# A change to a kernel

A Trainium2 kernel in Tile. Each change is traced through the code before it is run; then its result is given, and at the end why.

## The inputs

From the reference program:

~~~python
D_MODEL = 1024
BATCH = 1
SEQ = 1024
DEPTH = 1
MEM_LEN = 256
ROPE_THETA = 10000.0
EPS = 1e-6
Q_BLOCK = 128
DSA_HEADS = 8
DSA_HEAD_DIM = 64
IDX_HEADS = 8
IDX_DIM = 64
TOPK_MAX = 256
MLA_HEADS = 8
MLA_NOPE = 64
MLA_ROPE = 32
MLA_QK = MLA_NOPE + MLA_ROPE
MLA_V = 64
MLA_Q_RANK = 256
MLA_KV_RANK = 128
MEM_HEADS = 4
MEM_HEAD_DIM = 64
N_GROUPS = 4
EXPERTS_PER_GROUP = 4
N_EXPERTS = N_GROUPS * EXPERTS_PER_GROUP
TOPK_IN_GROUP = 2
D_EXPERT = 256
DSA_WIDTH = DSA_HEADS * DSA_HEAD_DIM
MLA_WIDTH = MLA_HEADS * MLA_V
IN_SIZES = (DSA_WIDTH, DSA_HEAD_DIM, DSA_HEAD_DIM, IDX_HEADS * IDX_DIM, IDX_DIM, IDX_HEADS,
            MLA_Q_RANK, MLA_KV_RANK, MLA_ROPE, D_MODEL, D_MODEL)
IN_OFFSETS = tuple(int(v) for v in np.cumsum(IN_SIZES)[:-1])
N_IN = int(sum(IN_SIZES))
kernel_name = 'hybrid_dsa_mla_hmoe_block'
~~~

The reference program's inputs, by name, type and shape:

~~~text
x: float32 [1, 1024, 1024]
mem: float32 [1, 256, 1024]
positions: int32 [1, 1024]
attn_norm_g: float32 [1, 1024]
w_in: float32 [1, 1024, 3688]
dsa_q_norm_g: float32 [1, 64]
dsa_k_norm_g: float32 [1, 64]
mla_cq_norm_g: float32 [1, 256]
mla_ckv_norm_g: float32 [1, 128]
mla_w_uq: float32 [1, 256, 768]
mla_w_ukv: float32 [1, 128, 1024]
mla_q_norm_g: float32 [1, 96]
mla_k_norm_g: float32 [1, 96]
w_branch_dsa: float32 [1, 512, 1024]
w_branch_mla: float32 [1, 512, 1024]
w_out: float32 [1, 1024, 1024]
mem_x_norm_g: float32 [1, 1024]
mem_norm_g: float32 [1, 1024]
mem_w_q: float32 [1, 1024, 256]
mem_w_kv: float32 [1, 1024, 512]
mem_q_norm_g: float32 [1, 64]
mem_k_norm_g: float32 [1, 64]
mem_w_o: float32 [1, 256, 1024]
moe_norm_g: float32 [1, 1024]
moe_w_group: float32 [1, 1024, 4]
moe_w_expert: float32 [1, 1024, 16]
moe_expert_bias: float32 [1, 16]
moe_w_gate: float32 [1, 16, 1024, 256]
moe_w_up: float32 [1, 16, 1024, 256]
moe_w_down: float32 [1, 16, 256, 1024]
~~~

## The kernel

This version passes the check below. Parts that the changes do not touch are left out, as marked.

~~~python
import math
from contextlib import ExitStack, nullcontext
from itertools import islice
import concourse.bass as bass
import concourse.tile as tile
from concourse import mybir
from concourse.bass import ds
F32 = mybir.dt.float32
F32R = mybir.dt.float32r
BF16 = mybir.dt.bfloat16
I32 = mybir.dt.int32
AF = mybir.ActivationFunctionType
OP = mybir.AluOpType
AX = mybir.AxisListType
PSUM = bass.MemoryType.PSUM
DRAM = bass.MemoryType.DRAM
S, D, T, KD = 1024, 1024, 8, 8
EPS = 1e-6
NEG = -float(2.0 ** 100)
NE = 16
EXP = 1280
ORDER_ = (0, 1, 15, 2, 8, 3, 9, 4, 10, 5, 11, 6, 12, 7, 13, 14)
LEAD_AT = 4
EARLY = 4
# ... lines 25 to 31 stand in the diff
        V, G = nc.vector, nc.gpsimd
        til = lambda sh, nm, dt=F32: rt.tile(sh, dt, name=nm)
        self.til = til
        self.lg = til([128, T, 20], "lg")
        self.bias = K.row('moe_expert_bias', 0, 16, "e_bias", rt)
        self.iot = til([128, 16], "iot_f")
        ioti = til([128, 16], "iot_i", I32)
        G.iota(ioti, pattern=[[1, 16]], base=0, channel_multiplier=0)
# ... lines 40 to 42 left out
        G.iota(toki, pattern=[[128, T]], base=-S, channel_multiplier=1)
        G.tensor_copy(rows[:, :, D + 3], toki)
        G.memset(rows[:, :, D + 4:ROW], 0.0)
# ... lines 46 to 49 left out
        self.U = til([128, 128], "U", BF16)
        G.tensor_scalar(self.U, K.tri, 0.0, None, op0=OP.is_lt)
        self.onesb = til([128, 128], "onesb", BF16)
        G.memset(self.onesb, 1.0)
        self.base = til([128, T + 1, 16], "base")
        G.tensor_scalar(self.base[:, 0], self.iot, float(EXP), None, op0=OP.mult)
        self.lift = til([128, 16], "lift")
        G.tensor_copy(self.lift, self.base[:, 0])
# ... lines 58 to 60 left out
    def step(self, t):
        for a, b in self.GROUPS:
# ... lines 63 to 67 left out
    def pump(self, n):
        while self.todo and n and not self.hold:
            n -= 1
            r = next(self.todo[0], 1)
            if r == 1:
                self.todo.pop(0)
            self.hold = r == 2 and n < 10 ** 5
    def group(self, t0, t1):
        K, til0 = self.K, self.til
        nc = K.nc
# ... lines 78 to 86 stand in the diff
        mx, m2 = til([128, n], "mx"), til([128, n], "m2")
        eq = til([128, n, 4], "eq")
        def first_max(src, o):
            V.tensor_reduce(mx, src, AX.X, OP.max)
            yield
            V.tensor_tensor(eq, src, bc(mx), op=OP.is_equal)
            yield
            V.tensor_mul(eq, eq, w4)
            yield
            V.tensor_reduce(m2, eq, AX.X, OP.max)
            yield
            V.tensor_tensor(o, eq, bc(m2), op=OP.is_equal)
            yield
        both = til([128, n, 2, 16], "both")
        A.activation(both[:, :, 0, :], l16, AF.Exp, scale=-1.0)
        og = til([128, n, 4], "og")
        yield from first_max(l4, og)
# ... lines 104 to 107 left out
        yield
        V.reciprocal(both[:, :, 0, :], both[:, :, 0, :])
        yield
        V.tensor_add(both[:, :, 1, :], both[:, :, 0, :], self.bias[:, None, :].to_broadcast([128, n, 16]))
        yield
        pr = til([128, n, 2, 4, 4], "pr")
        ab = til([128, n, 2, 4], "ab")
        for z in (1, 0):
            V.tensor_mul(pr[:, :, z], both[:, :, z].rearrange("p t (g j) -> p t g j", g=4), og[:, :, :, None].to_broadcast([128, n, 4, 4]))
            yield
        for z in (1, 0):
            V.tensor_reduce(ab[:, :, z], pr[:, :, z].rearrange("p t g j -> p t j g"), AX.X, OP.add)
            yield
# ... lines 121 to 123 left out
        for z in range(2):
            yield from first_max(bg, o[:, :, z])
            if z == 0:
                V.scalar_tensor_tensor(bg, o[:, :, 0], -3.0e38, bg, op0=OP.mult, op1=OP.add)
            V.tensor_mul(oc[:, :, z].rearrange("p t (g j) -> p t g j", g=4), og[:, :, :, None].to_broadcast([128, n, 4, 4]), o[:, :, z][:, :, None, :].to_broadcast([128, n, 4, 4]))
            yield
        sel = til([128, n, 16], "sel", BF16)
        V.tensor_add(sel, oc[:, :, 0], oc[:, :, 1])
        selr = sel.rearrange("p t e -> p (t e)")
# ... lines 133 to 140 stand in the diff
        yield
        V.tensor_reduce(a_, tmp4, AX.X, OP.add)
        yield
        pg, den = til([128, n], "pg"), til([128, n], "den")
        V.tensor_reduce(pg, dg, AX.X, OP.add)
        yield
        V.tensor_reduce(den, a_, AX.X, OP.add)
        yield
        V.tensor_mul(den, den, pg)
        V.tensor_mul(tmp1, oc[:, :, 0], self.iot[:, None, :].to_broadcast([128, n, 16]))
        yield
        V.reciprocal(den, den)
        V.tensor_reduce(self.rows[:, t0:t1, D + 2], tmp1, AX.X, OP.add)
        yield
# ... lines 155 to 163 stand in the diff
        V.tensor_reduce(pc, tmp, AX.X, OP.add)
        yield
        self.last_ix = V.tensor_copy(ix, pc)
        yield
        for t in range(n):
            for z in range(2):
                q = nc.gpsimd.indirect_dma_start(out=K.d_xs[:], out_offset=bass.IndirectOffsetOnAxis(ap=ix[:, t, z:z + 1], axis=0), in_=self.rows[:, t0 + t], in_offset=None)
                for p in self.puts:
                    K.tc.declare_no_dep(q.ins, p.ins, reason="other rows of the table")
# ... lines 173 to 180 stand in the diff
            V.tensor_tensor(self.base[:, t1], self.base[:, t1], self.lift, op=OP.max)
    def lead(self):
        V, til = self.K.nc.vector, self.til
        key, m, num = til([128, 16], "lkey"), til([128, 1], "lmx"), til([128, 16], "lnum")
        own, e = til([128, 2, 16], "lown"), til([128, 2], "le")
        V.tensor_sub(key, self.base[:, LEAD_AT], self.base[:, 0])
        V.scalar_tensor_tensor(key, key, 16.0, self.w16, op0=OP.mult, op1=OP.add)
# ... lines 188 to 198 left out
    def places(self, lp):
        nc = self.K.nc
        V, G = nc.vector, nc.gpsimd
        til = lambda sh, nm, dt=F32: lp.tile(sh, dt, name=nm)
        key, cnt = til([128, 16], "key"), self.til([128, 16], "cnt")
        V.tensor_sub(cnt, self.base[:, T], self.base[:, 0])
        V.scalar_tensor_tensor(key, cnt, 16.0, self.w16, op0=OP.mult, op1=OP.add)
        V.tensor_scalar(key[:, 0:1], key[:, 0:1], 131072.0, None, op0=OP.add)
        V.scalar_tensor_tensor(key, self.shift, 65536.0, key, op0=OP.mult, op1=OP.add)
        gt, oh, ex = (til([128, 16, 16], nm) for nm in ("gt", "oh", "ex"))
        rank, v, nb = til([128, 16], "rank"), til([1, 2, 16], "ex_s"), self.nb
        V.tensor_tensor(gt, key[:, None, :].to_broadcast([128, 16, 16]), key[:, :, None].to_broadcast([128, 16, 16]), op=OP.is_gt)
        V.tensor_reduce(rank, gt, AX.X, OP.add)
        V.tensor_tensor(oh, rank[:, None, :].to_broadcast([128, 16, 16]), self.iot[:, :, None].to_broadcast([128, 16, 16]), op=OP.is_equal)
        V.tensor_mul(ex, oh, self.iot[:, None, :].to_broadcast([128, 16, 16]))
# ... lines 214 to 216 left out
        V.tensor_mul(ex[0:1], oh[0:1], cnt[0:1, None, :].to_broadcast([1, 16, 16]))
# ... lines 218 to 224 left out
        V.tensor_scalar(cbi, cbi, 7, None, op0=OP.logical_shift_right)
        V.tensor_copy(cb, cbi)
        V.tensor_sub(cb, cb, room[:, 1])
        V.tensor_tensor(v[:, 1], v[:, 1], room[:, 0], op=OP.is_gt)
        V.tensor_mul(cb, cb, v[:, 1])
        V.tensor_copy(nb[:, 32:48], cb)
        V.tensor_reduce(cb[:, 0:1], cb, AX.X, OP.add)
# ... lines 232 to 238 stand in the diff
        V, A, G = nc.vector, nc.scalar, nc.gpsimd
        g = mc.tile([128, 2, KD], F32, name="g_cols")
        for i, nm in enumerate(('mem_x_norm_g', 'moe_norm_g')):
            nc.sync.dma_start(g[:, i], I[nm][0].rearrange("(k p) -> p k", p=128))
        u.wq = []
        for k0 in range(0, KD, 2):
            raw = K.wraw.tile([128, 512], F32, name="wr")
            hi, lo = wq.tile([128, 512], F32R, name="mwh", bufs=4), wq.tile([128, 512], F32R, name="mwl", bufs=4)
            for i in range(2):
                h, k = slice(i * 256, i * 256 + 256), k0 + i
                nc.sync.dma_start(raw[:, h], I['mem_w_q'][0, k * 128:(k + 1) * 128, :])
                K.split_g(hi[:, h], lo[:, h], raw[:, h], g[:, 0, k:k + 1])
                u.wq.append((hi[:, h], lo[:, h]))
        raw = K.wraw.tile([128, 512], F32, name="wr")
        wr = raw[:, 0:160].rearrange("p (k n) -> p k n", k=KD)
        nc.sync.dma_start(wr[:, :, 0:4], I['moe_w_group'][0].rearrange("(k p) n -> p k n", p=128))
        nc.sync.dma_start(wr[:, :, 4:20], I['moe_w_expert'][0].rearrange("(k p) n -> p k n", p=128))
        V.tensor_mul(wr, wr, g[:, 1, :, None].to_broadcast([128, KD, 20]))
        u.wr = mc.tile([128, KD, 40], F32R, name="w_router")
        K.split(u.wr[:, :, 0:20], u.wr[:, :, 20:40], wr)
        u.two = mc.tile([40, 20], F32, name="two")
# ... lines 260 to 266 stand in the diff
        u.kst = mc.tile([128, 2, 2, 256], F32R, name="mkst2")
        nc.sync.dma_start(u.kst.bitcast(F32), K.d_memk.bitcast(F32))
        u.half = mc.tile([128, 2], F32, name="half1")
        G.memset(u.half, 0.0)
        for e in range(2):
            G.memset(u.half[64 * e:64 * e + 64, e:e + 1], 1.0)
        u.ap = cl.enter_context(K.tc.tile_pool(name="ma", bufs=2))
        u.junk = lambda: u.ap.tile([128, 2, 256], F32, name="mq_sq", bufs=1)
# ... lines 275 to 283 stand in the diff
        if i % 2 == 1 and 0 <= i - 1 < T:
            u.A((i - 1) // 2)
        if i in (3, 4):
            u.om_router(i % 2)
        u.route.pump(3)
    def om_router(u, j):
        K, nc = u.K, u.K.nc
        ps = K.acc()[:, 0:20]
        for h in range(2):
            q = K.tp()
            raw = K.wraw.tile([128, 512], F32, name="wr")
            nc.sync.dma_start(raw, K.I['mem_w_o'][0, j * 128:j * 128 + 128, h * 512:h * 512 + 512])
            for i in range(4):
                nc.tensor.transpose(q[:, i * 128:i * 128 + 128], raw[:, i * 128:i * 128 + 128], K.ident)
            t = u.junk().rearrange("p a b -> p (a b)")
            nc.scalar.activation(t, q, AF.Copy)
# ... lines 300 to 302 left out
    def A(u, p):
        K, nc = u.K, u.K.nc
        xT = u.quarter(p)
        ms = u.d['ms', p] = u.ap.tile([128, 2], F32, name="mms")
        for i in range(2):
            t = 2 * p + i
            nc.scalar.activation(u.ap.tile([128, D], BF16, name="mjunk", bufs=1), u.x[:, t, 0:D], AF.Square, scale=1.0 / 32, accum_out=ms[:, i:i + 1])
# ... lines 310 to 316 left out
    def B(u, p):
        K, nc, V = u.K, u.K.nc, u.K.nc.vector
        xT = u.d.pop(('xT', p))
        ps = K.acc().rearrange("p (j s) -> p j s", j=2)
        for j in range(2):
            c = slice(j * 128, j * 128 + 128)
# ... lines 323 to 327 left out
        for k in range(KD):
            for i in range(2):
                nc.tensor.matmul(r, u.wr[:, k], xT[i][:, k], start=k + i == 0, stop=k + i == KD)
        rs = u.ap.tile([40, 256], F32, name="mr", bufs=1)
        nc.scalar.activation(rs, r, AF.Copy)
        u.d['r', p] = rs
        sq = u.junk()
        nc.scalar.activation(sq, ps, AF.Square, scale=0.125)
# ... lines 336 to 340 left out
        V.tensor_scalar(e, u.d.pop(('ms', p)), EPS, EPS, op0=OP.add, op1=OP.mult)
        v, sc = u.ap.tile([128, 8], F32, name="mmv"), u.ap.tile([128, 8], F32, name="msc")
        V.tensor_tensor(v.rearrange("p (i h) -> p i h", i=2), q.rearrange("p (i h) -> p i h", i=2), e[:, :, None].to_broadcast([128, 2, 4]), op=OP.add)
        y = K.rsqrt(v, (128, 8), eps=False)
# ... lines 345 to 347 left out
    def C(u, t):
        K, nc, V = u.K, u.K.nc, u.K.nc.vector
# ... lines 350 to 352 left out
        s_ = slice(i * 128, i * 128 + 128)
        sp = K.sps().rearrange("p a (b k) -> p (a b) k", b=2)
        for h in range(4):
            j, r = h % 2, slice(64 * (h // 2), 64 * (h // 2) + 64)
            kh, kl = u.kst[r, 0, j], u.kst[r, 1, j]
            K.mm3(sp[:, h], (hi[r, j, s_], lo[r, j, s_]), (kh, kl), True, True)
        mx, rs = u.ap.tile([128, 4], F32, name="mmx"), u.ap.tile([128, 4], F32, name="mrs")
        V.tensor_reduce(mx, sp, AX.X, OP.max)
        V.scalar_tensor_tensor(mx, mx, -1.0, sc, op0=OP.mult, op1=OP.mult)
        P = Pst[:, i]
# ... lines 363 to 369 stand in the diff
            p, rs = t // 2, u.d.pop(('r', t // 2))
            ps = K.acc()[:, 0:40]
            for i in range(2):
                nc.tensor.matmul(ps[:, 20 * i:20 * i + 20], rs[:, i * 128:i * 128 + 128], u.two, start=True, stop=True)
            nc.scalar.activation(u.route.lg[:, 2 * p:2 * p + 2, :], ps.rearrange("p (t n) -> p t n", t=2), AF.Copy)
        _, _, _, Pst, Tst = u.d['q', t // 2]
        P, PT = Pst[:, t % 2], Tst[:, t % 2]
        for j in range(2):
            q = K.tp()
            for e in range(2):
                for kb in range(2):
                    o = (2 * e + kb) * 128
                    nc.tensor.transpose(q[:, o:o + 128], P[:, 2 * e + j, kb * 128:kb * 128 + 128], K.ident)
# ... lines 383 to 385 left out
            else:
                nc.scalar.activation(PT[:, j], q, AF.Copy)
    def E(u, t):
        K, nc, V = u.K, u.K.nc, u.K.nc.vector
        tk = lambda t: slice(t * 128, (t + 1) * 128)
        if t == 0:
            u.wo = K.wcols(K.I['mem_w_o'][0], 2, (0, 1024))
        PT = u.d['q', t // 2][4][:, t % 2]
        o = K.acc()[:, 0:256]
        for j in range(2):
# ... lines 396 to 402 stand in the diff
            for j in range(2):
# ... lines 404 to 422 stand in the diff
        om = u.d.pop(('om', t))
        for j in range(2):
            K.mm3(ps, (om[:, 0, j * 128:j * 128 + 128], om[:, 1, j * 128:j * 128 + 128]), (u.wor[:, j, 0], u.wor[:, j, 1]), j == 0, j == 1)
        lg, y = u.route.lg[:, t], u.d.pop(('y', t))
        nc.vector.tensor_add(lg, lg, ps)
        nc.vector.tensor_scalar(lg, lg, y, None, op0=OP.mult)
        u.route.step(t)
class Hybrid:
    def __init__(self, ctx, tc, I, out, dbg=None, upto=99):
        self.ctx, self.tc, self.nc, self.I, self.out = ctx, tc, tc.nc, I, out
        self.dbg, self.upto = dbg, upto
    def dump(self, name, ap):
        if self.dbg is not None and name in self.dbg:
            self.nc.sync.dma_start(self.dbg[name], ap)
    def row(self, name, off, n, tname, pool=None):
        t = (pool or self.cst).tile([128, n], F32, name=tname)
        src = self.I[name]
        self.nc.sync.dma_start(t, bass.AP(tensor=src.tensor, offset=src.offset + off, ap=[[0, 128], [1, n]]))
        return t
    def split(self, hi, lo, src):
        self.nc.scalar.activation(hi, src, AF.Copy)
        self.nc.vector.tensor_sub(lo, src, hi.bitcast(F32))
    def split_pool(self, hi, lo, src):
        self.nc.scalar.activation(hi, src, AF.Copy)
        self.nc.gpsimd.tensor_sub(lo, src, hi.bitcast(F32))
    def split_g(self, hi, lo, src, g):
        self.nc.scalar.activation(hi, src, AF.Copy, scale=g)
        self.nc.vector.scalar_tensor_tensor(lo, src, g, hi.bitcast(F32), op0=OP.mult, op1=OP.subtract)
    def mm3(self, out, a, b, start, stop):
        mm = self.nc.tensor.matmul
# ... lines 453 to 461 stand in the diff
        return y
    def wpiece(self, srcs, width, pool=None, g=None, dve=False):
        wraw, wp = pool or (self.wraw, self.wp)
        raw = wraw.tile([128, 512], F32, name="wr")
        for ap, o in srcs:
            self.nc.sync.dma_start(raw[:, o:o + ap.shape[-1]], ap)
        hi = wp.tile([128, 512], F32R, name="wh")
        lo = wp.tile([128, 512], F32R, name="wl")
        if g is not None:
            self.split_g(hi[:, :width], lo[:, :width], raw[:, :width], g)
        else:
            (self.split if dve else self.split_pool)(hi[:, :width], lo[:, :width], raw[:, :width])
# ... lines 474 to 485 left out
    def rope_to(self, out, x, C, Sn, H, half, t1, t2, n_out_bcast=False):
        nc = self.nc
        nc.vector.tensor_mul(t1, x, C)
        nc.vector.tensor_mul(t2[:, :, 0:half], x[:, :, half:2 * half], Sn[:, :, 0:half])
        nc.vector.tensor_mul(t2[:, :, half:2 * half], x[:, :, 0:half], Sn[:, :, half:2 * half])
        nc.vector.tensor_add(out, t1, t2)
    def rms_rows(self, xt, grow, xn, hi, lo):
        nc = self.nc
        ss = self.sm.tile([128, 1], F32, name="ss1")
        nc.scalar.activation(xn, xt, AF.Square, scale=1.0 / 32, accum_out=ss)
        rs = self.rsqrt(ss, (128, 1))
        nc.vector.scalar_tensor_tensor(xn, xt, rs, grow, op0=OP.mult, op1=OP.mult)
        if hi is not None:
            self.transpose_rows(xn, hi, lo)
    def transpose_rows(self, xn, hi, lo):
        for h in range(2):
            p = self.tp().rearrange("p (a b) -> p a b", a=4)
            for i in range(4):
                k = 4 * h + i
                self.nc.tensor.transpose(p[:, i, :], xn[:, k * 128:(k + 1) * 128], self.ident)
            self.split(hi[:, 4 * h:4 * h + 4], lo[:, 4 * h:4 * h + 4], p)
    def build(self):
        tc, nc, ctx = self.tc, self.nc, self.ctx
        self.cst = ctx.enter_context(tc.tile_pool(name="cst", bufs=1))
        self.sm = ctx.enter_context(tc.tile_pool(name="sm", bufs=4))
# ... lines 511 to 535 left out
    def consts(self):
# ... lines 537 to 539 left out
        nc.gpsimd.iota(jp, pattern=[[1, 128]], base=0, channel_multiplier=-1)
# ... lines 541 to 552 left out
    def tables(self, pool):
        nc, I = self.nc, self.I
        G = nc.gpsimd
        pi = pool.tile([128, T], I32, name="pos_i")
        p = I['positions']
        nc.sync.dma_start(pi, bass.AP(tensor=p.tensor, offset=p.offset, ap=[[1, 128], [128, T]]))
        inv = self.row('inv_freq', 0, 32, "inv", pool)
        gq = self.row('dsa_q_norm_g', 0, 64, "g_q", pool)
        nc.vector.tensor_scalar_mul(gq, gq, -0.125)
        gk = self.row('dsa_k_norm_g', 0, 64, "g_k", pool)
        mq = self.row('mla_q_norm_g', 64, 32, "g_mq", pool)
        mk = self.row('mla_k_norm_g', 64, 32, "g_mk", pool)
# ... lines 565 to 568 left out
        nc.vector.tensor_mul(ang, pf[:, :, None].to_broadcast([128, T, 32]), inv[:, None, :].to_broadcast([128, T, 32]))
# ... lines 570 to 579 left out
        C = pool.tile([128, T, 2, 32], F32, name="tC")
# ... lines 581 to 584 left out
        nc.scalar.activation(Sn[:, :, 0, :], ang, AF.Sin, scale=-1.0)
        nc.vector.scalar_tensor_tensor(k, ang, -1.0, ang, op0=OP.mult, op1=OP.max)
        nc.scalar.activation(C[:, :, 0, :], k, AF.Sin, bias=hpi, scale=-1.0)
        nc.scalar.activation(C[:, :, 1, :], C[:, :, 0, :], AF.Copy)
        halves = lambda a: a.rearrange("p t (a b) -> p t a b", a=2)
        def put(dst, o, tab):
            w = math.prod(tab.shape[2:])
            nc.sync.dma_start(dst.rearrange("(t p) c -> p t c", p=128)[:, :, o:o + w], tab if len(tab.shape) == 3 else tab.rearrange("p t a b -> p t (a b)"))
        def scaled(E, g, c_, s_, n, name):
# ... lines 594 to 596 left out
            for a in range(2):
                E.tensor_mul(co[:, :, a, :], c_[:, :, a, :], gb[:, None, a, :].to_broadcast([128, T, n]))
                E.tensor_mul(so[:, :, a, :], s_[:, :, a, :], gb[:, None, 1 - a, :].to_broadcast([128, T, n]))
            return tab
        C16, S16 = C[:, :, :, 0:32:2], Sn[:, :, :, 0:32:2]
        put(self.d_tab, 0, scaled(G, gk, C, Sn, 32, "tab"))
        put(self.d_tab, 128, C)
# ... lines 604 to 606 left out
        put(self.d_tabq, 0, scaled(G, gq, C, Sn, 32, "tab"))
    def rope_on(self, E, out, x, C, Sn, half, t1, t2, A=None):
        E.tensor_mul(t1, x, C)
        E.tensor_mul(t2[:, :, 0:half], x[:, :, half:2 * half], Sn[:, :, 0:half])
        E.tensor_mul(t2[:, :, half:2 * half], x[:, :, 0:half], Sn[:, :, half:2 * half])
        (A or E).tensor_add(out, t1, t2)
    def prep(self):
        tc, nc, I = self.tc, self.nc, self.I
        V, A, G = nc.vector, nc.scalar, nc.gpsimd
        c = ExitStack()
        self.psum(c, "ps1", 2, 2, 2)
        self.wraw = c.enter_context(tc.tile_pool(name="wraw", bufs=4))
        self.wp = c.enter_context(tc.tile_pool(name="wp", bufs=10))
# ... lines 620 to 627 left out
        W = I['w_in'][0]
        tk = lambda t: slice(t * 128, (t + 1) * 128)
# ... lines 630 to 643 left out
        def project(ws, n, t):
# ... lines 645 to 648 left out
            A.activation(ev, ps[:, :n], AF.Copy)
# ... lines 650 to 654 left out
        class Stats:
            def __init__(u):
                u.d = {}
            def __call__(u, i):
                if i not in u.d:
                    u.d[i] = self.sm.tile([128, 17], F32, name="ms")
# ... lines 661 to 663 left out
        xp = c2.enter_context(tc.tile_pool(name="xp", bufs=1, side="right"))
        kp = c2.enter_context(tc.tile_pool(name="kp", bufs=2, side="right"))
        xt = {}
        def load_x(t):
            xt[t] = xp.tile([128, D], F32, name="xt", bufs=3)
            (nc.sync if t < 3 else nc.gpsimd).dma_start(xt[t], I['x'][0, tk(t), :])
        load_x(0)
        grow = self.row('attn_norm_g', 0, D, "grow", xp)
        load_x(1)
        ckv_row = self.row('mla_ckv_norm_g', 0, 128, "ckv_row", hp)
        cq_row = self.row('mla_cq_norm_g', 0, 256, "cq_row", hp)
        ms = Stats()
        ev, st2, cTs, kvb = {}, {}, {}, {}
        xj = xp.tile([128, D], BF16, name="xj", bufs=1)
        def square_x(t):
            A.activation(xj, xt[t], AF.Square, scale=1.0 / 32, accum_out=ms(t)[:, 0:1])
        A.activation(xj[:, 0:128], self.ident, AF.Square)
        square_x(0)
        for i in range(T + 7):
            if i + 1 < T:
                square_x(i + 1)
            y = self.rsqrt(ms(i)[:, 0:11], (128, 11))
            if i < T:
                xn = xp.tile([128, D], F32, name="xn", bufs=2)
                V.scalar_tensor_tensor(xn, xt[i], y[:, 0:1], grow, op0=OP.mult, op1=OP.mult)
                self.transpose_rows(xn, hT[0][:, :, tk(i)], hT[1][:, :, tk(i)])
                if i + 2 < T:
                    load_x(i + 2)
            if i == 0:
# ... lines 693 to 697 left out
                ukv = [self.wpiece([(I['mla_w_ukv'][0, :, j * 512:(j + 1) * 512], 0)], 512) for j in range(2)]
            t = i - 1
            if 0 <= t < T:
                e = ev[t] = project(ws, n, t)
                nxt = ms(i + 2)
                jk = s2()
                A.activation(jk[:, 0:64], e[:, 0:64], AF.Square, scale=0.125, accum_out=nxt[:, 1:2])
                A.activation(jk[:, 64:192], e[:, 200:328], AF.Square, scale=128.0 ** -0.5, accum_out=nxt[:, 2:3])
                sk = self.sm.tile([128, 1], F32, name="sskpe", bufs=6)
                A.activation(jk[:, 192:224], e[:, 328:360], AF.Square, scale=96.0 ** -0.5, accum_out=sk)
                st2[t] = sk
            t = i - 3
            if 0 <= t < T:
                e = ev.pop(t)
# ... lines 712 to 719 left out
                t1 = kp.tile([128, 2, 64], F32, name="kt1")
# ... lines 721 to 723 left out
                self.rope_on(G, kd[:, :, 0, :], x2, TC, TS, 32, t1, t2)
                A.activation(kd[:, :, 1, :], kd[:, :, 0, :], AF.Copy)
# ... lines 726 to 741 left out
            if 0 <= t < T:
                nxt = ms(i + 2)
                cT = cTs.pop(t)
# ... lines 745 to 748 left out
                A.activation(kv, pu.rearrange("p j (h d) -> p (j h) d", h=4), AF.Copy)
                jk = s2().rearrange("p (h d) -> p h d", h=8)
                A.activation(jk, kv[:, :, 0:64], AF.Square, scale=96.0 ** -0.5)
# ... lines 752 to 754 left out
            if 0 <= t < T:
                kv = kvb.pop(t)
                nc.sync.dma_start(self.d_mv[tk(t)], kv[:, :, 64:128])
                kb = kp.tile([128, 8, 96], F32, name="kb")
                G.tensor_mul(kb[:, :, 0:64], kv[:, :, 0:64], y[:, 3:11, None].to_broadcast([128, 8, 64]))
                G.tensor_mul(kb[:, :, 64:96], st2[t][1].to_broadcast([128, 8, 32]), y[:, 3:11, None].to_broadcast([128, 8, 32]))
# ... lines 761 to 776 left out
        for i in range(2, T + 2):
# ... lines 778 to 780 left out
            if 2 <= t < T:
                e = ev.pop(t).rearrange("p (h d) -> p h d", h=8)
                tb = tabs(t)
                t1 = s2().rearrange("p (h d) -> p h d", h=8)
                t2 = s2().rearrange("p (h d) -> p h d", h=8)
                dup = qp.tile([128, 1024], F32, name="dup", bufs=1).rearrange("p (h a d) -> p h a d", h=8, a=2)
                C = tb[:, 128:192][:, None, :].to_broadcast([128, 8, 64])
                Sn = tb[:, 192:256][:, None, :].to_broadcast([128, 8, 64])
                self.rope_on(V, dup[:, :, 0, :], e, C, Sn, 32, t1, t2, G)
                A.activation(dup[:, :, 1, :], dup[:, :, 0, :], AF.Copy)
# ... lines 791 to 793 left out
            if 2 <= t < T:
                qst = qsts.pop(t)
# ... lines 796 to 818 left out
        g1 = self.row('mem_q_norm_g', 0, 64, "g_mq2", mkp)
        g2 = self.row('mem_k_norm_g', 0, 64, "g_mk2", mkp)
        G.tensor_mul(gqk, g1, g2)
        g_m = mkp.tile([128, KD], F32, name="g_m")
        nc.sync.dma_start(g_m, I['mem_norm_g'][0].rearrange("(k p) -> p k", p=128))
        ms = self.sm.tile([128, 17], F32, name="ms")
        for b in range(2):
            m_ = mkp.tile([128, D], F32, name="mrow")
            nc.gpsimd.dma_start(m_, I['mem'][0, tk(b), :])
            A.activation(s2().bitcast(BF16), m_, AF.Square, scale=1.0 / 32, accum_out=ms[:, b:b + 1])
            self.transpose_rows(m_, mh[0][:, :, tk(b)], mh[1][:, :, tk(b)])
        ym = mkp.tile([128, 2], F32, name="mem_y")
        V.tensor_copy(ym, self.rsqrt(ms[:, 0:2], (128, 2)))
        for cols, o in (((1224, 1480), 0), ((0, 512), 256)):
            ws, n = chunk([cols], (self.wraw, up) if o == 0 else None)
            for t in range(T):
                at = -20 + 8 * t if o == 0 else 20 + 3 * t
                with tc.issue_after(score_mm[min(at, 47)] if at >= 0 else score_mm[-1]) if at >= 0 else ExitStack():
# ... lines 837 to 843 left out
        steps = self.topk(tkp, sc, off, [hp.tile([128, S], F32, name=nm) for nm in ("ik_hi", "ik_lo")], s2)
        with tc.issue_after(last_sc.ins):
            next(steps)
        def queries(c2):
            ms = Stats()
            qe, raw = {}, {}
# ... lines 850 to 852 left out
            uq = [self.wpiece([(I['mla_w_uq'][0, k * 128:(k + 1) * 128, j * 384:(j + 1) * 384], 0)], 384, pool=(self.wraw, up)) for k in range(2) for j in range(2)]
            for i in range(T + 6):
                nxt = ms(i + 2)
                y = self.rsqrt(ms(i)[:, 0:17], (128, 17)) if i > 1 else None
                t = i - 2
                if 0 <= t < T:
                    e = raw.pop(t)
# ... lines 860 to 868 left out
                    t1, t2, qn = (half().rearrange("p (h d) -> p h d", h=8) for _ in range(3))
                    G.tensor_mul(qn, e[:, 256:768].rearrange("p (h d) -> p h d", h=8), y[:, 9:17, None].to_broadcast([128, 8, 64]))
                    C = tb[:, 0:64][:, None, :].to_broadcast([128, 8, 64])
                    Sn = tb[:, 64:128][:, None, :].to_broadcast([128, 8, 64])
                    self.rope_on(V if t % 2 else G, qn, qn, C, Sn, 32, t1, t2, G)
                    nc.sync.dma_start(self.d_q[tk(t)], qn)
                t = i - 3
                if 0 <= t < T:
                    cT = cTs.pop(t)
                    q_ = qe[t] = qp.tile([128, 8, 96], F32, name="qe", bufs=4)
                    qj = q_.rearrange("p (j h) d -> p j (h d)", j=2)
                    for j in range(2):
# ... lines 881 to 884 left out
                        A.activation(qj[:, j], pu, AF.Copy)
                    jk = qp.tile([128, 768], F32, name="jq", bufs=1).rearrange("p (h d) -> p h d", h=8)
                    A.activation(jk, q_, AF.Square, scale=96.0 ** -0.5)
                    V.tensor_reduce(nxt[:, 1:9], jk, AX.X, OP.add)
                t = i - 5
                if 0 <= t < T:
                    q_ = qe.pop(t)
                    tb = qp.tile([128, 64], F32, name="tabm")
                    nc.sync.dma_start(tb, self.d_tabq[tk(t), 128:192])
                    G.tensor_mul(q_, q_, y[:, 1:9, None].to_broadcast([128, 8, 96]))
                    mC = tb[:, 0:32][:, None, :].to_broadcast([128, 8, 32])
                    mS = tb[:, 32:64][:, None, :].to_broadcast([128, 8, 32])
# ... lines 897 to 899 left out
                if i < T:
                    e = raw[i] = qp.tile([128, 768], F32, name="qraw")
                    nc.sync.dma_start(e, self.d_raw[tk(i), :])
                    A.activation(half()[:, 0:256], e[:, 0:256], AF.Square, scale=1.0 / 16, accum_out=nxt[:, 0:1])
                    jk = half().rearrange("p (h d) -> p h d", h=8)
                    A.activation(jk, e[:, 256:768].rearrange("p (h d) -> p h d", h=8), AF.Square, scale=0.125)
                    V.tensor_reduce(nxt[:, 9:17], jk, AX.X, OP.add)
                yield
        def gates(c0, side=None):
            a = 1640 + 512 * c0
            ws, n = chunk([(a, a + 512)])
            for f in range(4):
                fs = slice(f * 128, (f + 1) * 128)
# ... lines 913 to 934 left out
        self.E = self.cE.enter_context(tc.tile_pool(name="ae", bufs=2, side="right"))
# ... lines 936 to 959 left out
    def memory_kv(self, mh, gqk, g_m, ym, s2):
        tc, nc, I = self.tc, self.nc, self.I
        V, A, G = nc.vector, nc.scalar, nc.gpsimd
# ... lines 963 to 968 left out
        ms = self.sm.tile([128, 17], F32, name="ms")
# ... lines 970 to 1004 left out
    def topk(self, wk, sc, off, spare, s2):
        nc = self.nc
        V, A = nc.vector, nc.scalar
# ... lines 1008 to 1018 left out
        V.tensor_tensor(bits, ones, bits, op=OP.logical_shift_left)
# ... lines 1020 to 1030 left out
        V.tensor_tensor(cur, cur, sgn, op=OP.bitwise_xor)
# ... lines 1032 to 1048 left out
        V.tensor_tensor(cur, cur, sgn, op=OP.bitwise_xor)
        V.tensor_scalar(m, cur, 31, 1, op0=OP.arith_shift_right, op1=OP.logical_shift_right)
        V.tensor_tensor(b, cur, m, op=OP.bitwise_xor)
        nc.gpsimd.tensor_tensor(b, b, bits[:, 0:1].to_broadcast([128, nb]), op=OP.add)
        V.tensor_scalar(m, b, 31, 1, op0=OP.arith_shift_right, op1=OP.logical_shift_right)
        V.tensor_tensor(b, b, m, op=OP.bitwise_xor)
        for i, t in enumerate(B):
            count(i, t)
        V.tensor_scalar(m, cnt, 256.0, None, op0=OP.is_ge)
# ... lines 1058 to 1063 left out
        for i, t in enumerate(B):
# ... lines 1065 to 1071 left out
            pre = spare[1][:, :Wd]
# ... lines 1073 to 1081 left out
    def pair_inputs(self, j, pool):
        nc, E = self.nc, self.E
        if j == 0:
            self.g96 = {}
            for k_, nm in (("q", 'mla_q_norm_g'), ("k", 'mla_k_norm_g')):
                g = self.g96[k_] = E.tile([96, 1], F32, name="g96" + k_, bufs=1)
                src = self.I[nm]
# ... lines 1089 to 1092 left out
        def heads_T(src, h, k_):
# ... lines 1094 to 1097 left out
            for b in range(2):
# ... lines 1099 to 1104 left out
                else:
                    raw = pool.tile([96, 512], F32, name="hT_raw", bufs=2)
# ... lines 1107 to 1120 left out
    def attention(self):
        tc, nc, I = self.tc, self.nc, self.I
        with ExitStack() as c:
# ... lines 1124 to 1126 left out
            P = lambda: ap.tile([128, 1024], F32, name="P", bufs=8)
# ... lines 1128 to 1136 left out
            class MLA:
# ... lines 1138 to 1166 left out
                def s1(u):
# ... lines 1168 to 1172 left out
                    def tr(kb):
                        p = self.tp().rearrange("p (k b q) -> p k b q", k=2, b=2)
                        for i in range(2):
                            for b in range(2):
                                src = zero if b == 0 and kb + i == 2 * u.J + 1 else u.Pt[b][:, (kb + i) * 128:(kb + i + 1) * 128]
# ... lines 1178 to 1230 left out
            class DSA:
                def __init__(u, t, par, st):
                    u.t, u.par, u.st = t, par, st
                def s0(u):
# ... lines 1235 to 1245 left out
                    for i in range(4):
# ... lines 1247 to 1253 left out
                        nc.vector.tensor_tensor_reduce(out=pv, in0=sp[:, 0:nch, 0:w], in1=mrow.rearrange("p (a b) -> p a b", a=nch),
                                                       scale=1.0, scalar=3e38, op0=OP.add, op1=OP.min, accum_out=low[:, i:i + 1])
# ... lines 1256 to 1334 left out
    def branch_inputs(self):
        tc, nc, I = self.tc, self.nc, self.I
        self.cE.close()
        self.cw, self.co = ExitStack(), ExitStack()
        self.wraw = self.cw.enter_context(tc.tile_pool(name="wraw2", bufs=4, side="right"))
# ... lines 1340 to 1343 left out
            def tile(u, sh, dt, name):
                i = u.n[name] = u.n.get(name, -1) + 1
                return (wy if i >= 32 or i % 8 < 2 else wx).tile(sh, dt, name=name)
# ... lines 1347 to 1352 left out
                st = self.wraw.tile([128, 512], F32, name="wr")
# ... lines 1354 to 1359 left out
    def merge(self):
        tc, nc, I = self.tc, self.nc, self.I
# ... lines 1362 to 1365 left out
        rt = self.ctx.enter_context(tc.tile_pool(name="rt", bufs=1))
# ... lines 1367 to 1400 left out
        mc = c2.enter_context(tc.tile_pool(name="mc", bufs=1, side="right"))
# ... lines 1402 to 1423 left out
    def moe(self, route):
        tc, nc, I = self.tc, self.nc, self.I
        V, G, A = nc.vector, nc.gpsimd, nc.scalar
# ... lines 1427 to 1430 left out
        right = lambda nm: c.enter_context(tc.tile_pool(name=nm, bufs=1, side="right"))
        e01, e2, e3, e4 = (left(nm) for nm in ("e01", "e2", "e3", "e4"))
        ra, ry, rx, r1, r2, r3 = (right(nm) for nm in ("ra", "ry", "rx", "r1", "r2", "r3"))
        rt = route.rt
# ... lines 1435 to 1439 left out
        def rows_in(n, ex, r, xg, early=False):
            at = slice(ex, ex + 1) if isinstance(ex, int) else ds(ex, 1)
# ... lines 1442 to 1480 left out
        def gate_up_in(m, ex, h):
            if m:
                raw = r2.tile([128, 2, 4, 256], F32, name="gu_raw", bufs=2)
                raw = [raw[:, z] for z in range(2)]
            else:
                raw = [ra.tile([128, D], F32, name="dn_raw", bufs=2).rearrange("p (c f) -> p c f", c=4) for _ in range(2)]
# ... lines 1487 to 1489 left out
        def gate_up(m, ex, halves, E=V, raws=None):
            ws = []
            for h in halves:
                raw = raws[h] if raws else gate_up_in(m, ex, h)
# ... lines 1494 to 1499 left out
        def down(i, ex, E=G):
            dn = []
            for f in range(2):
                raw = ra.tile([128, D], F32, name="dn_raw", bufs=2)
# ... lines 1504 to 1619 left out
        with ExitStack() as c:
# ... lines 1621 to 1625 left out
            with tc.If(nov > 0):
                zero = op.tile([128, ROW], F32, name="o_zero")
                G.memset(zero, 0.0)
                row, part = op.tile([128, 16], F32, name="o_row"), op.tile([128, 16], I32, name="o_row_i")
# ... lines 1630 to 1632 left out
                for a, b, room in runs:
                    r = room // 128
                    with tc.For_i(a, b, 1) as s_:
                        ne = nc.values_load(nb[0:1, ds(s_ + 32, 1)], min_val=0, max_val=9 - r)
                        ex = nc.values_load(nb[0:1, ds(s_ + 16, 1)], min_val=0, max_val=NE - 1)
                        with tc.For_i(0, ne, 1) as k:
                            ix, it, iw = op.tile([128, 1], I32, name="oix"), op.tile([128, 1], I32, name="oit"), op.tile([128, 1], F32, name="oiw")
                            at, f, num = op.tile([128, 2], F32, name="oat"), op.tile([128, 4], F32, name="of"), route.cnt[:, ds(ex, 1)]
# ... lines 1641 to 1648 left out
                            w0, w1, e0, t0 = (g0[:, D + i:D + i + 1] for i in range(4))
# ... lines 1650 to 1690 left out
def kernel(**inputs):
# ... lines 1692 to 1695 left out
    arrays, I = {}, {}
    given = {n: np.ascontiguousarray(inputs[n]) for n in ORDER}
    given['inv_freq'] = inv_freq()
    for name, a in given.items():
        arrays[f"in_{name}_dram"] = a
        I[name] = nc.dram_tensor(f"in_{name}_dram", a.shape, mybir.dt.from_np(a.dtype), kind="ExternalInput").ap()
# ... lines 1702 to 1707 left out
~~~

## The check

Each version is built for the chip and then run in the instruction-level simulator with its race detector on. The run must end, and the outputs must be finite and agree with the reference within bounds. A version can fail by a data race, a semaphore race, a deadlock, NaN or inf, wrong values, a read of memory that it has not written, or a refusal by the build. The simulator fills memory that was never written with NaN and refuses most reads of bytes that still belong to an earlier tile. Tile gives a tile its slot at its first write; tiles of one tag take their slots in the order in which the code first writes them, while other ready work may be reordered; a deadlock over slots is found when the kernel is built. The race detector takes semaphore waits and drains, with what follows from them, as order. Queue order serves between TensorE's matmuls and transposes, except in the row-tile case below; on another engine it does not order a compute instruction's write after an earlier compute instruction's read, whatever the distance. It also counts as data races, when nothing orders them, two engines on one PSUM bank and 32-partition quadrant, reads included; two matmuls from different row tiles of one tiling mode into one bank and quadrant; and two Pool instructions in which different Q7 cores both read or both write the same 16 partitions, the cores being counted from each operand's start partition. A wait on an engine's compute instruction covers its earlier compute instructions. Most reads of SBUF or PSUM bytes last written under another tensor's name are refused, padding included.

## Change 1, to the kernel above

~~~diff
--- before.py
+++ after.py
@@ -25,7 +25,7 @@
 ROW = D + 8
 ROOM = 2 * (256,) + 2 * (224,) + 2 * (192,) + 2 * (160,) + 5 * (128,) + 3 * (96,)
 class Route:
-    GROUPS = ((0, 2), (2, 4), (4, 6), (6, 8))
+    GROUPS = ((0, 4), (4, 8))
     def __init__(self, K, rt, rows):
         self.K, self.rt = K, rt
         nc = K.nc
@@ -78,9 +78,7 @@
         V, G, A = nc.vector, nc.gpsimd, nc.scalar
         n = t1 - t0
         def til(sh, nm, dt=F32):
-            a = list(sh).index(n, 1)
-            t = self.rt.tile([*sh[:a], 2, *sh[a + 1:]], dt, name=nm, bufs=2)
-            return t[(slice(None),) * a + (slice(0, n),)]
+            return self.rt.tile(sh, dt, name=nm)
         l4, l16 = self.lg[:, t0:t1, 0:4], self.lg[:, t0:t1, 4:20]
         bc = lambda a, m=4: a[:, :, None].to_broadcast([128, n, m])
         w4 = self.w4[:, None, :].to_broadcast([128, n, 4])
@@ -133,8 +131,11 @@
         yield 2
         w = n * 16
         pre = K.tp()
-        nc.tensor.matmul(pre[:, 128:128 + w], self.onesb, selr, start=True, stop=True)
-        nc.tensor.matmul(pre[:, 0:w], self.U, selr, start=True, stop=True)
+        for t in range(n):
+            nc.tensor.matmul(pre[:, 128:144], self.onesb, sel[:, t], start=t == 0, stop=t == n - 1)
+        nc.tensor.matmul(pre[:, 0:w], self.U, selr, start=True, stop=n == 1)
+        for t in range(n - 1):
+            nc.tensor.matmul(pre[:, 16 * t + 16:w].rearrange("p (t e) -> p t e", e=16), self.onesb, sel[:, t:t + 1].to_broadcast([128, n - 1 - t, 16]), start=False, stop=t == n - 2)
         yield
         tmp4, tmp1 = til([128, n, 2, 4], "tmp4"), til([128, n, 16], "tmp1")
         V.tensor_mul(tmp4, o, ag[:, :, None, :].to_broadcast([128, n, 2, 4]))
@@ -155,9 +156,7 @@
         V.tensor_mul(self.rows[:, t0:t1, D:D + 2], a_, bc(den, 2))
         yield
         pos, tmp, pc, ix = til([128, n, 16], "pos"), til([128, n, 2, 16], "tmp16"), til([128, n, 2], "pc"), til([128, n, 2], "ix", I32)
-        V.tensor_add(self.base[:, t0 + 1], self.base[:, t0], pre[:, 128:144])
-        yield
-        V.tensor_add(pos, pre[:, 0:w].rearrange("p (t e) -> p t e", e=16), self.base[:, t0:t1])
+        V.tensor_add(pos, pre[:, 0:w].rearrange("p (t e) -> p t e", e=16), self.base[:, t0:t0 + 1].to_broadcast([128, n, 16]))
         yield
         V.tensor_mul(tmp, oc, pos[:, :, None, :].to_broadcast([128, n, 2, 16]))
         yield
@@ -173,8 +172,7 @@
                 self.puts.append(q)
                 if t0 >= EARLY:
                     self.late.append(q)
-        for t in range(1, n):
-            V.tensor_add(self.base[:, t0 + t + 1], self.base[:, t0 + t], pre[:, 128 + 16 * t:144 + 16 * t])
+        V.tensor_add(self.base[:, t1], self.base[:, t0], pre[:, 128:144])
         if t1 == LEAD_AT:
             self.lead()
         if t1 == EARLY:
@@ -232,7 +230,8 @@
         V.tensor_copy(nb[:, 48:49], cb[:, 0:1])
         return nb
 class Memory:
-    STEPS = T + 11
+    E_AT = (8, 8, 9, 9, 10, 11, 12, 13)
+    STEPS = T + 9
     def __init__(u, K, x, mc, wq, quarter, route, cl):
         u.K, u.x, u.mc, u.quarter, u.route, u.cl = K, x, mc, quarter, route, cl
         nc, I = K.nc, K.I
@@ -260,7 +259,12 @@
         G.memset(u.two, 0.0)
         for e in range(2):
             G.tensor_add(u.two, u.two, K.ident[0:40, 20 * e:20 * e + 20])
-        u.g_o = K.row('moe_norm_g', 0, D, "g_o", mc)
+        u.g_o = mc.tile([128, D], F32, name="g_o")
+        for h in range(2):
+            raw = K.wraw.tile([128, 512], F32, name="wr")
+            src = I['moe_norm_g']
+            nc.sync.dma_start(raw, bass.AP(tensor=src.tensor, offset=src.offset + 512 * h, ap=[[0, 128], [1, 512]]))
+            G.tensor_copy(u.g_o.rearrange("p (c i) -> p c i", c=8)[:, :, 64 * h:64 * h + 64], raw.rearrange("p (i c) -> p c i", c=8))
         u.wor, u.wr0 = mc.tile([128, 2, 2, 20], F32R, name="w_o_router"), wr
         u.vz = mc.tile([128, 2, 2, 192], F32, name="mvz2")
         nc.sync.dma_start(u.vz, K.d_memv)
@@ -275,9 +279,11 @@
         u.d = {}
     def step(u, i):
         u.route.hold = False
-        for f, t, n in ((u.G, i - 10, T), (u.D, i - 5, T), (u.C, i - 4, T), (u.E, i - 8, T), (u.F, i - 9, T)):
-            if 0 <= t < n:
-                f(t)
+        at = lambda lag: [t for t in range(T) if u.E_AT[t] + lag == i]
+        for f, ts in ((u.G, at(2)), (u.D, [i - 5]), (u.C, [i - 4]), (u.E, at(0)), (u.F, at(1))):
+            for t in ts:
+                if 0 <= t < T:
+                    f(t)
             u.route.pump(3)
         if i % 2 == 1 and 0 <= i - 3 < T:
             u.B((i - 3) // 2)
@@ -363,7 +369,8 @@
         for h in range(4):
             nc.scalar.activation(P[:, h], sp[:, h], AF.Exp, bias=mx[:, h:h + 1], scale=sc[:, h:h + 1], accum_out=rs[:, h:h + 1])
         V.reciprocal(rs, rs)
-        nc.gpsimd.tensor_mul(P, P, rs[:, :, None].to_broadcast([128, 4, 256]))
+        for h in range(4):
+            nc.scalar.activation(P[:, h], P[:, h], AF.Copy, scale=rs[:, h:h + 1])
     def D(u, t):
         K, nc = u.K, u.K.nc
         if t % 2 == 0:
@@ -396,7 +403,7 @@
             for e in range(2):
                 for kb in range(2):
                     nc.tensor.matmul(o[:, tk(j)], u.vz[:, kb, j, 64 * e:64 * e + 128], PT[:, j, 2 * e + kb], start=e == 0 and kb == 0, stop=e == 1 and kb == 1)
-        om = u.d['om', t] = u.ap.tile([128, 2, 256], F32R, name="om", bufs=3)
+        om = u.d['om', t] = u.ap.tile([128, 2, 256], F32R, name="om", bufs=4)
         K.split(om[:, 0], om[:, 1], o)
         for n in range(2):
             ps = K.acc()
@@ -404,19 +411,17 @@
                 K.mm3(ps, (om[:, 0, tk(j)], om[:, 1, tk(j)]), u.wo[j][n], j == 0, j == 1)
             xs = u.x[:, t, n * 512:(n + 1) * 512]
             V.tensor_add(xs, ps, xs)
-        ms = u.d['ms2', t] = u.ap.tile([128, 1], F32, name="mms2")
+        ms = u.d['ms2', t] = u.ap.tile([128, 1], F32, name="mms2", bufs=5)
         nc.scalar.activation(u.ap.tile([128, D], BF16, name="mjunk", bufs=1), u.x[:, t, 0:D], AF.Square, scale=1.0 / 32, accum_out=ms)
         nc.scalar.dma_start(K.out[0, tk(t), :], u.x[:, t, 0:D])
     def F(u, t):
         K, nc = u.K, u.K.nc
-        y = u.d['y', t] = u.ap.tile([128, 1], F32, name="my2", bufs=3)
-        nc.vector.tensor_copy(y, K.rsqrt(u.d.pop(('ms2', t)), (128, 1)))
+        y = u.d['y', t] = u.ap.tile([128, 1], F32, name="my2", bufs=5)
+        K.rsqrt(u.d.pop(('ms2', t)), (128, 1), out=y)
         xn = u.ap.tile([128, D], F32, name="mxn", bufs=1)
         for h in range(2):
-            m = slice(h * 512, h * 512 + 512)
-            nc.scalar.activation(xn[:, m], u.x[:, t, m], AF.Copy, scale=y)
-        nat = lambda v: v.rearrange("p (i c) -> p c i", c=8)
-        nc.vector.tensor_mul(u.x[:, t, 0:D].rearrange("p (c i) -> p c i", c=8), nat(xn), nat(u.g_o))
+            nc.scalar.activation(xn.rearrange("p (c i) -> p c i", c=8)[:, :, 64 * h:64 * h + 64], u.x[:, t, 512 * h:512 * h + 512].rearrange("p (i c) -> p c i", c=8), AF.Copy, scale=y)
+        nc.vector.tensor_mul(u.x[:, t, 0:D], xn, u.g_o)
     def G(u, t):
         K, nc = u.K, u.K.nc
         ps = K.acc()[:, 0:20]
@@ -453,9 +458,9 @@
         mm(out, a[0], b[0], start=start, stop=False)
         mm(out, a[0], b[1], start=False, stop=False)
         mm(out, a[1], b[0], start=False, stop=stop)
-    def rsqrt(self, v, shape, eps=True):
+    def rsqrt(self, v, shape, eps=True, out=None):
         nc, n = self.nc, shape[-1]
-        y = self.sm.tile([128, 17], F32, name="rq_y")[:, :n]
+        y = self.sm.tile([128, 17], F32, name="rq_y")[:, :n] if out is None else out
         if eps:
             nc.gpsimd.tensor_scalar(v, v, EPS, None, op0=OP.add)
         nc.gpsimd.tensor_tensor(y, v, self.mhalf.to_broadcast([128, n]), op=OP.pow)
~~~

### Trace

1. The diff in order.
- `GROUPS` becomes two groups of four tiles.
- `til` in `group` allocates `self.rt.tile(sh, dt, name=nm)`, so one slot instead of `bufs=2`.
- The `pre` bank: totals go to columns 128:144, running counts to 0:64.
- `pos` adds `base[:, t0]` broadcast; `base[:, t1]` is written by a single `tensor_add`.
- `E_AT` and `STEPS` reschedule E, F and G.
- `g_o` is loaded through two `wr` tiles and permuted by Pool.
- `P` is normalised on ScalarE.
- `om` gets 4 buffers, `mms2` and `my2` get 5.
- F permutes in the activation; `rsqrt` gains `out`.

2. Do the new groups fit `EARLY = 4` and `LEAD_AT = 4`? The first group has t1 = 4, so `lead()` and the `lift` maximum both run at its end, after `V.tensor_add(self.base[:, t1], self.base[:, t0], pre[:, 128:144])`. The second has t0 = 4, so `t0 >= EARLY` puts its stores in `late`. The boundaries match.

3. Can one slot per group tile deadlock? `pump` advances only `self.todo[0]`, and pops it before the next. Every first write by group two is therefore coded after every access by group one. `ix` in group two must wait for eight indirect DMAs of group one, which depend on nothing in group two. No cycle arises. Sizes: two slots of extent 2 become one of extent 4, so the payload is equal.

4. The prefix sums, n = 4, w = 64. Four matmuls accumulate into 128:144, with start at t = 0 and stop at t = 3: the total of the group. Then `U` writes 0:64 with start=True. Does this destroy 128:144? The Trainium skill's PSUM page says that the first matmul of a group clears status bits across the bank, not data, and the totals group has already ended. The values stay, to be read by VectorE.

5. Added terms: t = 0 writes 16:64 with `sel[:, 0:1]` broadcast to [128,3,16]; t = 1 writes 32:64 with two copies; t = 2 writes 48:64 with one. All have start=False on columns whose bits `U` set, so they add. Tile 3 receives sel0 + sel1 + sel2 beside its own `U` prefix. Every partition receives them, since `onesb` is 128 wide. Output and moving operand have 48, 32 and 16 elements, well within one bank. One engine issues them all with one row tile (K = 128), so queue order serves.

6. Is `pos` equal to the old value? Old: prefix in the tile plus `base[t]`, with `base[t]` accumulated per tile. New: prefix plus earlier tiles of the group plus `base[t0]`. Same integers in fp32. `base[:, 1:4]` and `base[:, 5:8]` are now never written; the printed readers use indices 0, `LEAD_AT` = 4, t1 and T = 8. Lines 188 to 198 are left out; the shown head of `lead` uses only 0 and 4.

7. Can `pre` hold a `tp` slot in a cycle? Its readers need `oc`, `base`, `pre` and earlier Vector results, none of which comes from a later `tp` tile. They can become ready while later transposes wait.

8. Schedule. D(t) runs at t + 5: 5, 6, 7, 8, 9, 10, 11, 12. E runs at 8, 8, 9, 9, 10, 11, 12, 13. Is any E before its D? E(1) at 8 against D(1) at 6; E(3) at 9 against D(3) at 8; E(4) at 10 against D(4) at 9; E(7) at 13 against D(7) at 12. None is early. F follows at 9 to 14 and G at 10 to 15. `STEPS` is 17, so the last index is 16, one step after G(7), as before (17 of last index 18). Each tile appears once in `at(lag)`, in rising order.

9. Does E write `x` before A reads it? A(p) is at 2p + 1: 1, 3, 5, 7. The first E is at 8. Every A is earlier in code.

10. Slots. `om`: E0, E1 at 8 and E2, E3 at 9 make four live. At 10, G0 and G1 come before E4, which reuses a slot already read in code. At 11, G2 and G3 precede E5. `mms2`: at step 9 four are live before F0 pops one; five exist. `my2`: F0, F1 at 9; G0, G1 at 10 precede F2, F3. None is overfilled. `om` adds 2 KiB a partition, the small tiles very little; the total cannot be formed.

11. `g_o`: raw element 8i + c of half h goes to c·128 + 64h + i, so `g_o[c·128 + j] = g[8j + c]`. F writes `xn[c·128 + 64h + i] = x[512h + 8i + c]·y`. The old result at (c, j) was x[8j + c]·y·g[8j + c]: identical. Both halves cover all 1024 columns, so no byte of `xn` or `g_o` is unwritten.

12. The two extra `wr` tiles: the router tile `u.wr0` still occupies one of four `wraw2` slots. Do the new ones starve? Each needs one DMA and one Pool copy, with no dependence on `om_router`, so they leave freely. Slots are taken from a free pool, so the kept tile does not block the turn of the others.

13. `P` on ScalarE: `activation(P[:, h], P[:, h], AF.Copy, scale=rs[:, h:h + 1])` multiplies in place, element on itself. `rs` comes from the accumulators, then the reciprocal on VectorE; Tile supplies the waits. The Copy with a per-partition scale is an SBUF operand form that `split_g` also uses, and ACTIVATE admits a pointer scale. P stays F32.

14. `rsqrt(..., out=y)`: Pool adds EPS into `ms2`, then writes `pow` to `my2` [128,1] before ScalarE in F and VectorE in G read it, under that same name. The removed copy took away only the hop through `rq_y`. The dependencies now run directly from Pool.

15. Weighing: no fault was met on a printed line. The riskiest access is the start=False accumulation beside the totals in one bank; it is closed by the totals group stopping before the `U` matmul, whose start clears bits only and then sets them for 0:64. The residue of doubt lies in the left-out lines of `lead` and `merge`, and in SBUF space. The forecast is a pass.

Verdict before the run: it passes the check (chance of passing: 80 in 100).

### Result

The version passed the check. It also gave the right result on a Trainium2 chip.

## Why change 1 passed

A near version read memory that it had not written, or went out of bounds:

~~~text
RuntimeError: Attempt to read data for sbuf tensor base_9696 (id: 1620) accessed memory that's potentially conflicting with
  - wr_4510 (line 470, 
~~~

From that version to this one:

~~~diff
--- before.py
+++ after.py
@@ -132,6 +132,9 @@
         w = n * 16
         pre = K.tp()
-        nc.tensor.matmul(pre[:, 128:128 + w], self.onesb, selr, start=True, stop=True)
-        nc.tensor.matmul(pre[:, 0:w], self.U, selr, start=True, stop=True)
+        for t in range(n):
+            nc.tensor.matmul(pre[:, 128:144], self.onesb, sel[:, t], start=t == 0, stop=t == n - 1)
+        nc.tensor.matmul(pre[:, 0:w], self.U, selr, start=True, stop=n == 1)
+        for t in range(n - 1):
+            nc.tensor.matmul(pre[:, 16 * t + 16:w].rearrange("p (t e) -> p t e", e=16), self.onesb, sel[:, t:t + 1].to_broadcast([128, n - 1 - t, 16]), start=False, stop=t == n - 2)
         yield
         tmp4, tmp1 = til([128, n, 2, 4], "tmp4"), til([128, n, 16], "tmp1")
@@ -154,7 +157,5 @@
         yield
         pos, tmp, pc, ix = til([128, n, 16], "pos"), til([128, n, 2, 16], "tmp16"), til([128, n, 2], "pc"), til([128, n, 2], "ix", I32)
-        V.tensor_add(self.base[:, t0 + 1], self.base[:, t0], pre[:, 128:144])
-        yield
-        V.tensor_add(pos, pre[:, 0:w].rearrange("p (t e) -> p t e", e=16), self.base[:, t0:t1])
+        V.tensor_add(pos, pre[:, 0:w].rearrange("p (t e) -> p t e", e=16), self.base[:, t0:t0 + 1].to_broadcast([128, n, 16]))
         yield
         V.tensor_mul(tmp, oc, pos[:, :, None, :].to_broadcast([128, n, 2, 16]))
@@ -172,6 +173,5 @@
                 if t0 >= EARLY:
                     self.late.append(q)
-        for t in range(1, n):
-            V.tensor_add(self.base[:, t0 + t + 1], self.base[:, t0 + t], pre[:, 128 + 16 * t:144 + 16 * t])
+        V.tensor_add(self.base[:, t1], self.base[:, t0], pre[:, 128:144])
         if t1 == LEAD_AT:
             self.lead()
~~~

In the near version, which has groups of four, `group` reads the running totals before it finishes writing them. In the near version, `pos` reads `self.base[:, t0:t1]`, four slices, while only slice t0 (set earlier) and `self.base[:, t0 + 1]` are written beforehand. For t0 = 0, slices 2 and 3 are written by the loop `for t in range(1, n)`, which stands after `pos`. With n = 2 that order was sound, because `t0:t1` covers only t0 and t0 + 1; this is what protected the passing kernel.

The message fits: a read of `base_9696` meets bytes that still belong to `wr_4510`, an earlier tile. It names no instruction, but the `pos` addition is the one read of `base` among the differing lines that meets unwritten slices; the left-out lines are the same in the version that passed, where slices 1 to 3 are never written.

In this version `pos` reads only `self.base[:, t0:t0 + 1].to_broadcast([128, n, 16])`. Slice 0 is set in the constructor and slice 4 by `V.tensor_add(self.base[:, t1], self.base[:, t0], pre[:, 128:144])`. The prefix over earlier tiles moves into PSUM: the `onesb` matmuls with `start=False` add sel0, sel0 + sel1 and sel0 + sel1 + sel2 to tiles 1, 2 and 3. The Trainium skill's PSUM page says a matmul without `first_mm` adds where the status bit is set, and the `U` matmul set it on columns 0:64.

The deciding rule, from the check and the message, is that the simulator refuses most reads of bytes that still belong to an earlier tile, the read of `base` by `pos` among them.

The trace in hindsight. The forecast was right. Step 6 decided it: it found that slices 1 to 3 and 5 to 7 are never written and that the printed readers use indices 0, 4 and 8 only; step 5 showed that PSUM supplies the missing sums. Recounted: group two starts from slice 4, column ranges 16:64, 32:64 and 48:64 hold 48, 32 and 16 elements, and G ends at 15 with `STEPS` 17. Step 15 ranked the PSUM accumulation as riskiest, whereas the near version failed on the `base` read. Step 6 rested partly on the left-out lines of `lead`, and step 15 left SBUF space open; the pass settles both for the simulator, and the chip run gave the right result.

To carry over. When the number of tiles handled per group grows, check for each slice of a running total whether its write stands before the read that now spans the larger group.
